# A change to a kernel

A Trainium2 kernel in raw Bass. Each change is traced through the code before it is run; then its result is given, and at the end why.

## The inputs

From the reference program:

~~~python
D_MODEL = 2048
BATCH = 1
SEQ = 256
DEPTH = 1
HEAD_DIM = 128
N_HEADS_TOTAL = D_MODEL // HEAD_DIM
N_HEADS_A = N_HEADS_TOTAL // 2
N_HEADS_B = N_HEADS_TOTAL - N_HEADS_A
DIFF_QK_DIM = HEAD_DIM // 2
WIDTH_A = N_HEADS_A * HEAD_DIM
WIDTH_B = N_HEADS_B * HEAD_DIM
MIX_WIDTH = WIDTH_A + WIDTH_B
IN_PROJ_WIDTH = 3 * WIDTH_A + 3 * WIDTH_B
DILATED_PATTERNS = ((128, 1), (512, 4), (2048, 16))
D_FF = -(-8 * D_MODEL // (3 * 256)) * 256
ROPE_THETA = 10000.0
RMS_EPS = 1e-6
Q_BLOCK = 128
MLSTM_HEADS = 8
MLSTM_QK_DIM = 128
MLSTM_V_DIM = 256
MLSTM_QK_WIDTH = MLSTM_HEADS * MLSTM_QK_DIM
MLSTM_V_WIDTH = MLSTM_HEADS * MLSTM_V_DIM
CHUNK = 64
CONV_WIDTH = D_MODEL
CONV_GROUPS = 16
CONV_K = 3
EPS = 1e-6
SPLIT_WIDTHS = (
    MLSTM_QK_WIDTH, MLSTM_QK_WIDTH,
    MLSTM_V_WIDTH, MLSTM_V_WIDTH, MLSTM_V_WIDTH,
    MLSTM_HEADS, MLSTM_HEADS,
    CONV_WIDTH, CONV_WIDTH, CONV_WIDTH, CONV_WIDTH,
    D_MODEL, D_MODEL,
)
IN_WIDTH = sum(SPLIT_WIDTHS)
def setup_inputs(seed=0):
    out = dict(first_inputs(seed))
    for name, value in second_inputs(seed + 1).items():
        if name != "x":
            out[name + "_2"] = value
    return out
def setup_inputs(seed=0):
    import zlib
    import numpy as np
    out = dict(_drawn_inputs(seed))
    spreads = {}
    factors = {'g_pre_attn': 3.55,
     'g_out_a': 4.558,
     'lambda_q1': 4.378,
     'lambda_k1': 8.0,
     'lambda_q2': 200.0,
     'g_subln_b': 6.363,
     'g_post_attn': 3.449,
     'g_pre_ffn': 2.77,
     'g_post_ffn': 3.972,
     'norm1_w_2': 6.491,
     'b_ada_2': 5.319,
     'headnorm_w_2': 200.0,
     'lambda_k2': 3.005}
    for name, (base, spread) in spreads.items():
        noise = np.random.default_rng([zlib.crc32(name.encode()), seed]).standard_normal(out[name].shape)
        drawn = base * np.exp(spread * noise) if base else spread * noise
        out[name] = __import__('jax').numpy.asarray(drawn.astype(out[name].dtype))
    for name, factor in factors.items():
        out[name] = (out[name] * factor).astype(out[name].dtype)
    return out
~~~

## The kernel

This version passes the check below. Parts that the changes do not touch are left out, as marked.

~~~python
import math
from collections import namedtuple
from contextlib import ExitStack
import numpy as np
import concourse.bass as bass
from concourse import mybir
F32 = mybir.dt.float32
F32R = mybir.dt.float32r
I32 = mybir.dt.int32
ALU = mybir.AluOpType
ACT = mybir.ActivationFunctionType
AX = mybir.AxisListType
RADD = bass.bass_isa.ReduceOp.add
P = 128
D = 2048
S = 256
NT = S // P
NK = D // P
HD = 128
NH = 8
QKD = 64
# ... lines 22 to 29 left out
LAMBDA_INIT = 0.8 - 0.6 * math.exp(0.0)
EPS = 1e-6
BIG = 1e30
SQUARES_BOUND = 3.4028235e38 / 256
RAWS = 4
HLS = 4
# ... lines 36 to 53 left out
EARLY = 3
# ... lines 55 to 57 left out
SUMS = [1, 2, 3, 4, 5, 6, 7, 9, 11, 12]
# ... lines 59 to 117 left out
class Section:
    def __init__(self, plan, name, body, n_iter, groups=0, per_slot_dmas=1):
        self.name, self.body, self.n_iter, self.groups = name, body, n_iter, groups
        self.n_chunks = len(body)
        self.n_halves = 2 * sum(kind == "W" for kind, *_ in body)
        self.n_ada = sum(kind == "A" for kind, *_ in body) // 8
        assert self.n_chunks % RAWS == 0 and self.n_halves % HLS == 0
        self.chunk0, self.half0, self.ada0, self.group0 = plan.chunks, plan.halves, plan.ada, plan.groups
        self.items, half, ada = [], 0, 0
# ... lines 127 to 138 left out
        self.before = list(plan.last)
# ... lines 140 to 146 left out
        plan.last = [self.freed(self.items[j], n - 1) for j in range(self.n_chunks - RAWS, self.n_chunks)]
# ... lines 148 to 151 left out
    def half(self, i, off):
        return self.half0 + i * self.n_halves + off
# ... lines 154 to 166 left out
class Plan:
    def __init__(self):
        self.chunks = self.halves = self.ada = self.groups = 0
        self.landed = [0] * RAWS
        self.last = [None] * RAWS
def first_body():
# ... lines 173 to 179 stand in the diff
            body.append(("A",))
    return body
def ffn_body():
    body = []
# ... lines 184 to 188 left out
def make_plan():
    plan = Plan()
    secs = {}
    def add(name, *a, **k):
        secs[name] = Section(plan, name, *a, **k)
# ... lines 194 to 204 left out
def build(nc, x, c, positions, w_ada, b_ada, g_pre_attn, w_in, g_out_a, lambda_q1, lambda_k1, lambda_q2,
# ... lines 206 to 208 left out
    secs = make_plan()
    ctx = ExitStack()
    with ctx:
# ... lines 212 to 216 left out
        PS = ctx.enter_context(nc.psum_tensor("PS", [P, 8, 512], F32))
        RAW = sb("RAW", [P, RAWS, 2048])
        HI = sb("HI", [P, HLS, 1024], F32R)
        LO = sb("LO", [P, HLS, 1024], F32R)
        XH = sb("XH", [P, NK, S], F32R)
        XL = sb("XL", [P, NK, S], F32R)
        X = sb("X", [P, NT, D])
        IDENT = sb("IDENT", [P, P])
        COL = sb("COL", [P, P])
        COL2 = COL[:, 96:114]
        CACT = sb("CACT", [P, 2, NK])
        MODT = sb("MODT", [64, P])
        SHB = sb("SHB", [P, 64])
        SCALE = sb("SCALE", [P, NK])
        MIXC = sb("MIXC", [P, 2])
# ... lines 232 to 234 left out
        SMALL = sb("SMALL", [P, 224])
        WIFH = sb("WIFH", [P, NK, 16], F32R)
        WIFL = sb("WIFL", [P, NK, 16], F32R)
        POSI = sb("POSI", [P, NT], I32)
# ... lines 239 to 241 left out
        POSF, RSTD, SQ, MEANSQ, ROOT = (SMALL[:, n:n + 2] for n in (0, 2, 4, 6, 8))
        LDOT, LEXP, LAM = SMALL[:, 10:12], SMALL[:, 12:14], SMALL[:, 14:15]
        MCOL = SMALL[:, 16:48].rearrange("p (g u h) -> p g u h", g=2, u=NT)
        MSQ, MROOT = SMALL[:, 48:64], SMALL[:, 64:80]
        HSQ, HROOT = SMALL[:, 80:112], SMALL[:, 112:144]
        DEN_A, DEN_B = SMALL[:, 144:145], SMALL[:, 145:146]
        NEG = lambda sc, n=1: SMALL[:, 146 + sc % 8:146 + sc % 8 + n]
        DEN = lambda sc, n=1: SMALL[:, 154 + sc % 8:154 + sc % 8 + n]
# ... lines 250 to 254 left out
        def region(at, *shape):
            n = int(np.prod(shape))
            assert at + n <= RF, (at, shape)
            v = R[:, at:at + n]
            if len(shape) == 2:
                return v.rearrange("p (a b) -> p a b", a=shape[0])
            if len(shape) == 3:
                return v.rearrange("p (a b c) -> p a b c", a=shape[0], b=shape[1])
            return v
        XN = region(0, NT, D)
        HT = region(4096, 4, 2 * S)
        JUNK = region(6144, 2048)
# ... lines 267 to 270 left out
        INV = region(17024, 96)
        LAMV = region(17120, 4, 64)
        LAMJ = region(17376, 64)
        VO = region(0, NT, 2048)
# ... lines 275 to 280 left out
        GGA = region(10240, 2048)
# ... lines 282 to 289 left out
        COS = region(20224, NT, 96)
        SIN = region(20416, NT, 96)
        OCB = region(20608, 2, HD)
# ... lines 293 to 300 stand in the diff
        V2 = region(4096, NT, 2048)
        YT = region(8192, NK, S)
# ... lines 303 to 316 left out
        GG2 = region(4096, 2048)
        G2 = region(6144, 1024)
# ... lines 319 to 327 stand in the diff
            head_ms head_root mix_rstd mix_ready mix_t mtb_ready part_out wo_sq wo_out y0_ready rows_in
            gg_in gg_ready post_done
            f_silu f_ready f_t xs_hi xs_lo m_in wif_hi wif_lo if_done if_ready if_t neg_f soft_f
# ... lines 331 to 342 left out
            def link(ins):
                count[0] += 1
                ins.then_inc(which, 1)
                eng.wait_ge(which, count[0])
# ... lines 347 to 349 left out
        FIRST_W = [it for it in secs["first"].items if it["kind"] == "W"]
# ... lines 351 to 358 left out
        def bank_of(g):
            return 2 * (g % 2)
# ... lines 361 to 368 left out
        def _(sp):
# ... lines 370 to 388 left out
            def stream(name):
                sec = secs[name]
                def emit(i):
                    for it in sec.items:
                        freed = sec.slot_free(i, it)
                        k = it["what"][0] + 4 * i
                        src = wides[name][bass.ds(now(k * P), P), :]
                        value = now(freed[1])
                        wait(sp, s.lo_ready if freed[0] == "W" else s.ada_step, value)
# ... lines 398 to 411 stand in the diff
                    g, k, _, _ = first_half(2 * n)
                    w, at, k = w_in[0], W_IN_COLS[g], 2 * k
# ... lines 414 to 451 left out
        def _(pool):
# ... lines 453 to 469 left out
            def gate_rows(a, bias, gain, GG, G1):
                for hf in range(2):
                    at = (a - ADA_BY_PE + hf) * 1024
                    cols = slice(hf * 1024, (hf + 1) * 1024)
# ... lines 474 to 495 left out
            for n, v in enumerate((g_pre_attn[0], g_pre_ffn[0], norm1_w_2[0])):
                pool.dma_start(VT[16 * n:16 * n + 16, :], v.rearrange("(t p) -> t p", p=P)).then_inc(s.small_in, 16)
            pool.dma_start(VT[48:96, :], conv_w_2[0].rearrange("j (t p) -> (j t) p", p=P)).then_inc(s.small_in, 16)
            pool.dma_start(VT[96:112, :], headnorm_w_2[0].rearrange("(t p) -> t p", p=P)).then_inc(s.small_in, 16)
            pool.dma_start(VT[112:113, :], g_out_a).then_inc(s.small_in, 16)
# ... lines 501 to 508 stand in the diff
            pool.dma_start(MASKB, k_mask_b).then_inc(s.mask_in, 16)
            pool.wait_ge(s.qk_t, 16)
            pool.dma_start(G_ROW, g_post_attn.to_broadcast([P, D])).then_inc(s.rows_in, 16)
            pool.wait_ge(s.s_done, 24)
            pool.dma_start(B_ROW, b_ada[:, 4096:6144].to_broadcast([P, D])).then_inc(s.rows_in, 16)
            for a in range(ADA_BY_PE, 16):
                reduce_ada(a)
# ... lines 516 to 524 stand in the diff
                .then_inc(s.m_in, 16)
            pool.dma_start(B_IF, b_in_2[0:1, GATES_AT:GATES_AT + 16].to_broadcast([P, 16])).then_inc(s.m_in, 16)
            pool.wait_ge(s.ha_t, 4)
            gate_rows(16, b_ada_2[:, 4096:6144], None, GG2, G2)
            pool.wait_ge(s.gg_ready, 2)
            pool.dma_start(NORMF, normf_w_2[None, :].to_broadcast([P, D])).then_inc(s.normf_in, 16)
        @block.scalar
        def _(act):
            link = chain(act, s.act_chain)
            def hi_half(sec, i, it, hf):
                h = sec.half(i, it["half"] + hf)
                if hf == 0:
                    act.wait_ge(landed[it["slot"]], sec.landed(i, it))
                wait(act, s.half_used, h + 1 - HLS)
                act.activation(HI[:, (it["half"] + hf) % HLS, :], RAW[:, it["slot"], hf * 1024:(hf + 1) * 1024],
                               ACT.Copy).then_inc(s.hi_ready, 1)
            def group_evac(g):
                q, sec = g % 2, secs["ffn"]
                act.wait_ge(s.half_used, sec.half(0, 16 * (g + 1)))
                wait(act, s.f_t, g - 1)
                act.activation(FG[:, q, :].rearrange("p (u n) -> p u n", u=NT),
                               PS[:, 4 * q:4 * q + 4:2, :], ACT.Silu).then_inc(s.f_silu, 1)
            def f_chunks(g):
                q = g % 2
                act.wait_ge(s.f_t, g + 1)
                act.activation(FT[:, 4 * g:4 * g + 4, :],
                               PS[:, 4 * q:4 * q + 2, :].rearrange("p b (k t) -> p (b k) t", t=S),
                               ACT.Copy).then_inc(s.group_out, 1)
            def stream(name):
                sec = secs[name]
# ... lines 555 to 566 stand in the diff
                    if u:
                        act.wait_ge(s.sq_done, squares.done)
                    squares.done += 1
                    act.activation(junk, src_of(u), ACT.Square, accum_out=SQ[:, u:u + 1]).then_inc(s.sq_done, 1)
            squares.done = 0
            def root(v):
                act.wait_ge(s.ms_ready, v + 1)
                act.activation(ROOT, MEANSQ, ACT.Sqrt).then_inc(s.root_ready, 1)
            def root_table():
                act.activation(SMALL[:, 174:175], ONES[:, 0:1], ACT.Sqrt)
            def row_norm(v, ready):
                sec = secs["ffn" if v == 2 else "second"]
                later = [it for it in sec.items if it["kind"] == "W"]
# ... lines 580 to 591 stand in the diff
            def modulate(t, n, at):
# ... lines 593 to 601 left out
                act.activation(XH[:, 2 * n:2 * n + 2, :], HT[:, n % 4, :].rearrange("p (k t) -> p k t", t=S), ACT.Copy)\
# ... lines 603 to 608 stand in the diff
            act.wait_ge(s.rstd_ready, 1)
            act.activation(XN[:, 0, :], X[:, 0, :], ACT.Copy, scale=RSTD[:, 0:1])
            act.activation(XN[:, 1, :], X[:, 1, :], ACT.Copy, scale=RSTD[:, 1:2]).then_inc(s.rows_normed, 1)
            for b in range(4):
# ... lines 613 to 622 stand in the diff
                if n == 0:
# ... lines 624 to 626 left out
                act.activation(XH[:, 2 * n:2 * n + 2, :], XT[:, 2 * n:2 * n + 2, :], ACT.Copy).then_inc(s.xh_ready, 1)
# ... lines 628 to 637 left out
            def unit_exps(e):
                nk = P * (unit(e)[1] + 1)
                act.wait_ge(s.neg_ready, e + 1)
                for sc in (2 * e, 2 * e + 1):
                    act.activation(PX[:, sc % 4, 0:nk], PX[:, sc % 4, 0:nk], ACT.Exp, bias=NEG(sc), scale=-1.0,
                                   accum_out=DEN(sc)).then_inc(s.exp_done, 1)
# ... lines 644 to 659 left out
            def unit_square(e):
                head, u = unit(e)
                act.wait_ge(s.oc_ready, e + 1)
                act.activation(OCB[:, e % 2, :], OCB[:, e % 2, :], ACT.Square, scale=1.0 / 16,
                               accum_out=HSQ[:, 16 * u + NH + head:16 * u + NH + head + 1]).then_inc(s.ssq_done, 1)
            def dilated_exps(i):
                act.wait_ge(s.neg_ready, 16 + i + 1)
                for u in range(NT):
                    sc, nk = 32 + 2 * i + u, P * (u + 1)
                    act.activation(PX[:, sc % 4, 0:nk], PX[:, sc % 4, 0:nk], ACT.Exp, bias=NEG(sc), scale=-1.0,
                                   accum_out=DEN(sc)).then_inc(s.exp_done, 1)
# ... lines 671 to 706 left out
            def mixa_hi(b):
                act.wait_ge(s.half_used, 88 + 2 * b + 2)
                act.wait_ge(s.mix_t, 5 + b)
                act.activation(XH[:, 4 * b:4 * b + 4, :], PS[:, 4:6, :].rearrange("p b (k t) -> p (b k) t", t=S), ACT.Copy,
                               scale=MIXC[:, 0:1]).then_inc(s.xh_ready, 1)
            def part_evac():
# ... lines 713 to 723 stand in the diff
                    qk_evac(*part)
# ... lines 725 to 771 left out
            act.wait_ge(s.mixc_ready, 1)
            act.wait_ge(s.xt_out, 4)
# ... lines 774 to 788 stand in the diff
                modulate(0, n, 32)
            sec = secs["ffn"]
            for it in sec.items:
# ... lines 792 to 794 left out
                for hf in range(2):
# ... lines 796 to 798 left out
                    if h >= 4:
                        hi_half(sec, 0, it, hf)
                    at = h % 16
                    if g and at == 3:
# ... lines 803 to 814 stand in the diff
            def soft_f():
                act.wait_ge(s.neg_f, 1)
                link(act.activation(ROW0, ROW0, ACT.Exp))
# ... lines 818 to 914 left out
            for h in range(HALVES_2 + EVAC):
# ... lines 916 to 922 left out
                if h == 8 * OUT_2:
                    root_table()
                beside(h)
# ... lines 926 to 949 stand in the diff
                for kk in range(4):
                    for u in range(NT):
# ... lines 952 to 983 stand in the diff
                emit(sec.n_iter - 1, True)
            def turn(src):
# ... lines 986 to 1010 left out
            used = [0, 0]
# ... lines 1012 to 1014 left out
            def ada_sum(a, hf):
# ... lines 1016 to 1135 left out
            for h in range(sec.n_halves):
                if h < 96:
                    g, n, start, stop = first_half(h)
                    bank = first_bank(g)
# ... lines 1140 to 1147 left out
                else:
                    g, k = W_OUT_CHUNKS[(h - 96) // 2]
                    n = 2 * k + h % 2
                    bank = 2 if h // 4 in (25, 27, 29) else 0
# ... lines 1152 to 1159 left out
                        pe.wait_ge(s.part_out, 1)
                    if h in (108, 110):
# ... lines 1162 to 1174 stand in the diff
                    continue
                g, k = it["what"]
                q = g % 2
                for hf in range(2):
                    h = it["half"] + hf
                    if k + hf == 0:
# ... lines 1181 to 1187 stand in the diff
                        f_turn(g - 1)
                    if g == 10 and k + hf == 13:
# ... lines 1190 to 1203 stand in the diff
                for k in (2 * pair, 2 * pair + 1):
                    for u in range(NT):
                        rows = slice(u * P, (u + 1) * P)
# ... lines 1207 to 1309 left out
        def _(dve):
# ... lines 1311 to 1314 left out
                dve.tensor_tensor(LO[:, slot, :], RAW[:, it["slot"], hf * 1024:(hf + 1) * 1024],
                                  HI[:, slot, :].bitcast(F32), ALU.subtract).then_inc(s.lo_ready, 1)
# ... lines 1317 to 1347 left out
            def gated(g):
                q = g % 2
                dve.wait_ge(s.f_silu, g + 1)
                v = FG[:, q, :].rearrange("p (u n) -> p u n", u=NT)
                dve.tensor_tensor(v, v, PS[:, 4 * q + 1:4 * q + 4:2, :], ALU.mult).then_inc(s.f_ready, 1)
            def stream(name):
                sec = secs[name]
                def emit(i):
                    for it in sec.items:
                        kk = it["what"][0]
                        k = 4 * i + kk
                        dve.wait_ge(s.xs_hi, k + 1)
# ... lines 1360 to 1365 stand in the diff
                dve.wait_ge(s.sq_done, squares)
# ... lines 1367 to 1376 stand in the diff
                dve.wait_ge(s.mod_ready, n + 4)
            def turned_low(t, n):
                pair = slice(2 * n, 2 * n + 2)
                dve.wait_ge(s.xh_ready, TURNED[t] + n + 1)
                dve.tensor_tensor(XL[:, pair, :], HT[:, n % 4, :].rearrange("p (k t) -> p k t", t=S), XH[:, pair, :].bitcast(F32),
                                  ALU.subtract).then_inc(s.x_ready, 1)
            def rows_and_first_halves(v, squares, t):
# ... lines 1384 to 1411 stand in the diff
                for quarter, dst in ((0.0, SIN), (0.25, COS)):
                    link(dve.tensor_scalar(ANK, ANG, 1.0 / (2 * math.pi), quarter, ALU.mult, ALU.add))
                    link(dve.tensor_scalar(ANK, ANK, ROUND, None, ALU.add))
                    link(dve.tensor_scalar(ANK, ANK, -ROUND, None, ALU.add))
                    link(dve.scalar_tensor_tensor(out=dst, in0=ANK, scalar=-TWO_PI_1, in1=ANG, op0=ALU.mult, op1=ALU.add))
                    for part in (TWO_PI_2, TWO_PI_3):
                        link(dve.scalar_tensor_tensor(out=dst, in0=ANK, scalar=-part, in1=dst, op0=ALU.mult, op1=ALU.add))
# ... lines 1419 to 1424 stand in the diff
            def first_scale(q):
                tiles = slice(4 * q, 4 * q + 4)
                dve.wait_ge(s.ada_sum, SUMS[q])
                v = SHB[:, 0:32].rearrange("p (s k) -> p s k", s=2)[:, :, tiles]
                dve.tensor_tensor(v, v, PS[:, 7, 0:8].rearrange("p (s k) -> p s k", s=2), ALU.add).then_inc(s.ada_out, 1)
                dve.wait_ge(s.ada_out, q + 1)
# ... lines 1431 to 1448 left out
            def rope(i):
# ... lines 1450 to 1454 left out
                half, tab = (QKD // 2, 64) if i < 4 else (HD // 2, 0)
# ... lines 1456 to 1534 left out
            def out_gain(n, g):
# ... lines 1536 to 1541 stand in the diff
                else:
                    dve.tensor_tensor(VO[:, :, cols], PS[:, bank:bank + 2, :], gain, ALU.mult).then_inc(s.wo_out, 1)
            def out_first_group():
                dve.wait_ge(s.half_used, 120)
                dve.wait_ge(s.part_out, 1)
                dve.tensor_tensor(VO[:, :, 0:512], PS[:, 2:4, :], PART, ALU.add).then_inc(s.y0_ready, 1)
            def beside_first(h):
# ... lines 1549 to 1592 left out
                if h == 123:
# ... lines 1594 to 1608 stand in the diff
                    if h < 8 * EARLY and h % (2 * EARLY) < 2:
# ... lines 1610 to 1612 left out
                    split_half(sec, 0, it, hf)
# ... lines 1614 to 1640 stand in the diff
                    ada_chunk(sec, it)
                    continue
                g = it["what"][0]
                for hf in range(2):
# ... lines 1645 to 1649 left out
                    if g and h % 16 == 5:
                        gated(g - 1)
            dve.wait_ge(s.mod_t, 1)
# ... lines 1653 to 1663 stand in the diff
                dve.wait_ge(s.if_done, 1)
                dve.tensor_tensor(GATE_T, PS[:, 4:6, 0:16], B_IF.unsqueeze(1).to_broadcast([P, NT, 16]), ALU.add)\
# ... lines 1666 to 1888 left out
~~~

## The check

Each version is built for the chip and then run in the instruction-level simulator with its race detector on. The run must end, and the outputs must be finite and agree with the reference within bounds. A version can fail by a data race, a semaphore race, a deadlock, NaN or inf, wrong values, a read of memory that it has not written, or a refusal by the build. The simulator fills memory that was never written with NaN and refuses most reads of bytes that still belong to an earlier tile.

## Change 1, to the kernel above

~~~diff
--- before.py
+++ after.py
@@ -173,7 +173,7 @@
     body = [("A",)] * 8
     for q in range(1, 4):
         for g in range(EARLY):
-            body += [("A",)] * (3, 3, 2)[g] + [("W", EARLY * (q - 1) + g)]
+            body += [("A",)] * (1, 3, 4)[g] + [("W", EARLY * (q - 1) + g)]
     for c in range(9, 64):
         body.append(("W", c))
         if c in ADA_BEHIND:
@@ -293,8 +293,7 @@
         OCA = [region(14336 + 256 * n, NT, HD) for n in range(4)]
         GG = region(17024, 2048)
         G1 = region(19072, 1024)
-        POSTT = region(0, 2048)
-        POSTJ = region(2048, 2048)
+        YG = region(0, NT, D)
         FT = region(0, NKF, S)
         FG = region(11264, 2, 1024)
         QK2 = region(0, NT, 2048)
@@ -319,9 +318,10 @@
         NORMF = region(6144, 2048)
         POST2 = region(0, 2, NT, 512)
         JUNK2 = region(8192, 512)
+        SQP = SMALL[:, 170:174].rearrange("p (u n) -> p u n", u=NT)
         SQ2 = SMALL[:, 176:184].rearrange("p (u i) -> p u i", u=NT)
-        names = """small_in c_in c_t x_in cols_t cols_ready mixc_ready cact_ready attn_in mask_in cs_done lam_ready
-            ada_step ada_sum ada_out acc_reduced sum_out mod_in mod_t mod_ready hi_ready lo_ready half_used group_out
+        names = """small_in c_in c_t x_in cols_t cols_ready mixc_ready cact_ready attn_in pos_in mask_in cs_done lam_ready
+            ada_step ada_sum ada_out acc_reduced sum_out mod_in mod_t mod_ready first_rows hi_ready lo_ready half_used group_out
             sq_done ms_ready root_ready rstd_ready rows_normed src_t xt_out pair_t pair_out xh_ready x_ready
             act_chain dve_chain pool_chain qk_out v_out qk_ready
             qk_t qt_ready s_done neg_ready exp_done t_ready scaled attn_ready r_ready pt_t pt_ready pv_done o_done oc_ready ssq_done
@@ -398,14 +398,17 @@
                         sp.dma_start(RAW[:, it["slot"], :], src).then_inc(landed[it["slot"]], 16)
                 looped(sp, sec, emit)
             sp.dma_start(IDENT[:], k_ident).then_inc(s.c_in, 16)
+            sp.dma_start(POSI[:], positions[0].rearrange("(u p) -> p u", p=P)).then_inc(s.pos_in, 16)
+            sp.dma_start(INV, k_inv.to_broadcast([P, 96])).then_inc(s.pos_in, 16)
             for n, v in enumerate((c[0], c_2[0])):
                 sp.dma_start(CT[16 * n:16 * n + 16, :], v.rearrange("(t p) -> t p", p=P)).then_inc(s.c_in, 16)
-            sp.dma_start(X[:], x[0].rearrange("(u p) d -> p u d", p=P)).then_inc(s.x_in, 16)
             sec = secs["first"]
             for it in sec.items:
                 slot_wait(sec, it)
                 if it["kind"] == "A":
                     ada_dma(sec, it)
+                    if it["j"] == 0:
+                        sp.dma_start(X[:], x[0].rearrange("(u p) d -> p u d", p=P)).then_inc(s.x_in, 16)
                     continue
                 n = it["what"][0]
                 if n < 48:
@@ -501,8 +504,6 @@
             pool.dma_start(VT[113:114, :], g_subln_b).then_inc(s.small_in, 16)
             pool.dma_start(MODT[0:32, :], b_ada[0, 0:4096].rearrange("(t p) -> t p", p=P)).then_inc(s.small_in, 16)
             pool.dma_start(MODT[32:64, :], b_ada[0, 6144:10240].rearrange("(t p) -> t p", p=P)).then_inc(s.small_in, 16)
-            pool.dma_start(POSI[:], positions[0].rearrange("(u p) -> p u", p=P)).then_inc(s.attn_in, 16)
-            pool.dma_start(INV, k_inv.to_broadcast([P, 96])).then_inc(s.attn_in, 16)
             for n, v in enumerate((lambda_q1, lambda_k1, lambda_q2, lambda_k2)):
                 pool.dma_start(LAMV[:, n, :], v.to_broadcast([P, QKD])).then_inc(s.attn_in, 16)
             pool.dma_start(MASKA, k_mask_a).then_inc(s.mask_in, 16)
@@ -516,9 +517,9 @@
             load_modulation(12, b_ada_2[0, 0:4096])
             reduce_ada(16)
             reduce_ada(17)
-            pool.wait_ge(s.post_done, 2)
+            pool.wait_ge(s.post_done, 4)
             gate_rows(10, b_ada[:, 10240:12288], g_post_ffn, GG, G1)
-            pool.wait_ge(s.post_done, 4)
+            pool.wait_ge(s.post_done, 8)
             pool.dma_start(MASKM, k_mask_m).then_inc(s.m_in, 16)
             pool.dma_start(SEL[0:MH, :, :], k_sel).then_inc(s.m_in, 16)
             pool.dma_start(WIF, w_in_2[0, :, GATES_AT:GATES_AT + 16].rearrange("(k p) n -> p k n", p=P))\
@@ -555,12 +556,24 @@
                 def emit(i):
                     first = isinstance(i, int) and i == 0
                     for it in sec.items:
-                        k = 4 * i + it["what"][0]
-                        act.wait_ge(s.half_used, sec.half0 if first else sec.half(i, it["half"]) - 6)
-                        act.activation(XH[:, it["what"][0], :], FT[:, bass.ds(k, 1), :].rearrange("p a t -> p (a t)"),
+                        kk = it["what"][0]
+                        k = 4 * i + kk
+                        if first:
+                            act.wait_ge(s.half_used, secs["ffn"].half(0, 160 + kk + 1))
+                            act.wait_ge(s.group_out, 1)
+                        else:
+                            act.wait_ge(s.half_used, sec.half(i, it["half"]) - 6)
+                            act.wait_ge(s.group_out, 11)
+                        act.activation(XH[:, kk, :], FT[:, bass.ds(k, 1), :].rearrange("p a t -> p (a t)"),
                                        ACT.Copy).then_inc(s.xs_hi, 1)
                         for hf in range(2):
+                            if first and kk == 1 and hf == 1:
+                                group_evac(10)
                             hi_half(sec, i, it, hf)
+                        if first and kk == 1:
+                            f_chunks(10)
+                        if first and kk == 3:
+                            root_table()
                 looped(act, sec, emit)
             def squares(src_of, junk):
                 for u in range(NT):
@@ -580,12 +593,13 @@
                 hi_half(sec, 0, later[0], 0)
                 hi_half(sec, 0, later[0], 1)
                 act.wait_ge(s.ms_ready, v)
-                for u in range(NT):
-                    act.wait_ge(s.post_done, ready + u + 1)
-                    if u:
-                        act.wait_ge(s.sq_done, squares.done)
+                for n in range(4):
+                    act.wait_ge(s.post_done, ready + n + 1)
+                    if n > 1:
+                        act.wait_ge(s.sq_done, squares.done - 1)
                     squares.done += 1
-                    act.activation(JUNK, X[:, u, :], ACT.Square, accum_out=SQ[:, u:u + 1]).then_inc(s.sq_done, 1)
+                    u, cols = n // 2, slice(1024 * (n % 2), 1024 * (n % 2) + 1024)
+                    act.activation(JUNK[:, cols], X[:, u, cols], ACT.Square, accum_out=SQP[:, u, n % 2:n % 2 + 1]).then_inc(s.sq_done, 1)
                 root(v)
                 hi_half(sec, 0, later[1], 0)
                 hi_half(sec, 0, later[1], 1)
@@ -603,6 +617,8 @@
                    .then_inc(s.xh_ready, 1)
             act.wait_ge(s.c_t, 1)
             act.activation(CACT[:].rearrange("p a k -> p (a k)"), PS[:, 0, 0:32], ACT.Silu).then_inc(s.cact_ready, 1)
+            act.wait_ge(s.dve_chain, 1)
+            root_table()
             act.wait_ge(s.x_in, 16)
             squares(lambda u: X[:, u, :], JUNKX)
             root(0)
@@ -613,10 +629,11 @@
                 act.wait_ge(s.src_t, b + 1)
                 act.activation(XT[:, 4 * b:4 * b + 4, :], PS[:, 2 * b:2 * b + 2, :].rearrange("p b (k t) -> p (b k) t", t=S),
                                ACT.Copy).then_inc(s.xt_out, 1)
-            act.wait_ge(s.lam_ready, 1)
-            act.activation(SIN, SIN, ACT.Sin).then_inc(s.cs_done, 1)
-            act.activation(COS, COS, ACT.Sin).then_inc(s.cs_done, 1)
-            act.activation(LEXP, LDOT, ACT.Exp).then_inc(s.cs_done, 1)
+            def tables():
+                act.wait_ge(s.lam_ready, 1)
+                act.activation(SIN, SIN, ACT.Sin).then_inc(s.cs_done, 1)
+                act.activation(COS, COS, ACT.Sin).then_inc(s.cs_done, 1)
+                act.activation(LEXP, LDOT, ACT.Exp).then_inc(s.cs_done, 1)
             sec = secs["first"]
             def x_pair(n):
                 act.wait_ge(s.mod_ready, n // 2 + 1)
@@ -713,11 +730,14 @@
                 act.wait_ge(s.half_used, 100)
                 act.activation(PART, PS[:, 0:2, :], ACT.Copy).then_inc(s.part_out, 1)
             def out_squares(n, g, src, used):
-                act.wait_ge(s.half_used, used)
                 if g == 0:
                     act.wait_ge(s.y0_ready, 1)
                 wait(act, s.wo_sq, 2 * n)
                 for u in range(NT):
+                    if g == 3 and u == 0:
+                        act.wait_ge(s.first_rows, 1)
+                    else:
+                        act.wait_ge(s.half_used, used)
                     act.activation(JUNKW[:, u, :], src[:, u, :], ACT.Square, accum_out=SQG[:, u, g:g + 1]).then_inc(s.wo_sq, 1)
             def beside_first(h):
                 if (part := qk_turn_at(h, 4)) is not None:
@@ -774,15 +794,32 @@
             for h in range(sec.n_halves + 4):
                 if 96 <= h < 100:
                     mixb_hi(h - 96)
+                if h == 0:
+                    hi_half(sec, 0, FIRST_W[0], 0)
+                    hi_half(sec, 0, FIRST_W[0], 1)
                 if h < 8 * EARLY and h % (2 * EARLY) < 2:
                     x_pair(first_half(h)[1])
-                if h < sec.n_halves:
+                if 2 <= h < sec.n_halves:
                     hi_half(sec, 0, FIRST_W[h // 2], h % 2)
+                if h == 5:
+                    tables()
                 beside_first(h)
             root(1)
             def post(v, sec):
-                act.wait_ge(s.half_used, sec.half(sec.n_iter, 0))
-                squares(lambda u: PS[:, 4 * u:4 * u + 4, :].rearrange("p c n -> p (c n)"), POSTJ)
+                for u in range(NT):
+                    if u:
+                        act.wait_ge(s.half_used, sec.half(sec.n_iter, 0))
+                    else:
+                        act.wait_ge(s.first_rows, 2)
+                    for n in (1, 0):
+                        if n == 0:
+                            act.wait_ge(s.wo_out, 6 + 2 * u)
+                        if squares.done > 7:
+                            act.wait_ge(s.sq_done, squares.done - 1)
+                        squares.done += 1
+                        act.activation(JUNK[:, 1024 * n:1024 * n + 1024],
+                                       PS[:, 4 * u + 2 * n:4 * u + 2 * n + 2, :].rearrange("p c n -> p (c n)"), ACT.Square,
+                                       accum_out=SQP[:, u, n:n + 1]).then_inc(s.sq_done, 1)
                 root(v)
             row_norm(2, 0)
             for n in range(4):
@@ -803,12 +840,9 @@
                         group_evac(g - 1)
                     if g and at == 13:
                         f_chunks(g - 1)
-            group_evac(10)
-            f_chunks(10)
-            root_table()
             stream("down")
             post(3, secs["down"])
-            row_norm(4, 2)
+            row_norm(4, 4)
             for n in range(4):
                 modulate(1, n, 0)
             sec = secs["second"]
@@ -926,24 +960,20 @@
             root(5)
         @block.tensor
         def _(pe):
-            def products(ready, slot, slot_k, bank_of, first, last):
+            def products(ready, slot, slot_k, bank_of, first, last, rows=range(NT)):
                 pe.wait_ge(s.hi_ready, ready)
-                for u in range(NT):
-                    rows = slice(u * P, (u + 1) * P)
-                    xh, xl = XH[:, slot_k, rows], XL[:, slot_k, rows]
+                for u in rows:
+                    xh, xl = (v[:, slot_k, u * P:(u + 1) * P] for v in (XH, XL))
+                    for x in (xh, xl):
+                        for cc in range(2):
+                            pe.matmul(PS[:, bank_of(u, cc), :], x, HI[:, slot, cc * 512:(cc + 1) * 512],
+                                      start=first and x is xh, stop=False)
+                pe.wait_ge(s.lo_ready, ready)
+                for u in rows:
                     for cc in range(2):
-                        cols, o = slice(cc * 512, (cc + 1) * 512), PS[:, bank_of(u, cc), :]
-                        pe.matmul(o, xh, HI[:, slot, cols], start=first, stop=False)
-                    for cc in range(2):
-                        cols, o = slice(cc * 512, (cc + 1) * 512), PS[:, bank_of(u, cc), :]
-                        pe.matmul(o, xl, HI[:, slot, cols], start=False, stop=False)
-                pe.wait_ge(s.lo_ready, ready)
-                for u in range(NT):
-                    rows = slice(u * P, (u + 1) * P)
-                    for cc in range(2):
-                        cols, o = slice(cc * 512, (cc + 1) * 512), PS[:, bank_of(u, cc), :]
-                        m = pe.matmul(o, XH[:, slot_k, rows], LO[:, slot, cols], start=False, stop=last)
-                m.then_inc(s.half_used, 1)
+                        m = pe.matmul(PS[:, bank_of(u, cc), :], XH[:, slot_k, u * P:(u + 1) * P],
+                                      LO[:, slot, cc * 512:(cc + 1) * 512], start=False, stop=last)
+                return m
             def f_turn(g):
                 q = g % 2
                 pe.wait_ge(s.f_ready, g + 1)
@@ -952,32 +982,56 @@
                         m = pe.transpose(PS[:, 4 * q + kk // 2, (kk % 2) * S + u * P:(kk % 2) * S + (u + 1) * P],
                                          FG[:, q, u * 512 + kk * P:u * 512 + (kk + 1) * P], IDENT[:])
                 m.then_inc(s.f_t, 1)
-            def narrow(sec, h, n, bank, start, stop):
+            def narrow(sec, h, n, bank, start, stop, us=range(NT)):
                 pe.wait_ge(s.hi_ready, sec.half(0, h) + 1)
                 for kk in range(2):
                     hi = HI[:, h % HLS, kk * 512:(kk + 1) * 512]
-                    for u in range(NT):
+                    for u in us:
                         rows = slice(u * P, (u + 1) * P)
                         pe.matmul(PS[:, bank + u, :], XH[:, 2 * n + kk, rows], hi, start=start and kk == 0, stop=False)
                         pe.matmul(PS[:, bank + u, :], XL[:, 2 * n + kk, rows], hi, start=False, stop=False)
                 pe.wait_ge(s.lo_ready, sec.half(0, h) + 1)
                 for kk in range(2):
                     lo = LO[:, h % HLS, kk * 512:(kk + 1) * 512]
-                    for u in range(NT):
+                    for u in us:
                         m = pe.matmul(PS[:, bank + u, :], XH[:, 2 * n + kk, u * P:(u + 1) * P], lo, start=False,
                                       stop=stop and kk == 1)
-                m.then_inc(s.half_used, 1)
+                if 1 in us:
+                    m.then_inc(s.half_used, 1)
+                return m
             def stream(name):
                 sec = secs[name]
                 def emit(i, last_pass=False):
                     first = isinstance(i, int) and i == 0
-                    for it in sec.items:
+                    if first:
+                        for k in range(2):
+                            pe.wait_ge(s.xs_lo, k + 1)
+                            for hf in range(2):
+                                products(sec.half(0, 2 * k + hf) + 1, 2 * k + hf, k, lambda u, cc: 4 * u + 2 * hf + cc, k == 0, False, (1,))
+                            if k == 0:
+                                f_turn(10)
+                        pe.wait_ge(s.group_out, 11)
+                        for k in range(2):
+                            for hf in range(2):
+                                products(sec.half(0, 2 * k + hf) + 1, 2 * k + hf, k, lambda u, cc: 4 * u + 2 * hf + cc, k == 0, False, (0,))\
+                                    .then_inc(s.half_used, 1)
+                    for it in sec.items[2 if first else 0:]:
                         k = it["what"][0]
+                        pe.wait_ge(s.xs_lo, 4 * i + k + 1)
+                        if last_pass and k == 3:
+                            for u in range(NT):
+                                for hf in range(2):
+                                    h = it["half"] + hf
+                                    m = products(sec.half(i, h) + 1, h % HLS, k, lambda u, cc: 4 * u + 2 * hf + cc, False, True, (u,))
+                                    if u == 1:
+                                        m.then_inc(s.half_used, 1)
+                                if u == 0:
+                                    m.then_inc(s.first_rows, 1)
+                            continue
                         for hf in range(2):
                             h = it["half"] + hf
-                            if hf == 0:
-                                pe.wait_ge(s.xs_lo, 4 * i + k + 1)
-                            products(sec.half(i, h) + 1, h % HLS, k, lambda u, cc: 4 * u + 2 * hf + cc, k == 0 and first, k == 3 and last_pass)
+                            products(sec.half(i, h) + 1, h % HLS, k, lambda u, cc: 4 * u + 2 * hf + cc, False, k == 3 and last_pass)\
+                                .then_inc(s.half_used, 1)
                 emit(0)
                 with pe.Fori(1, sec.n_iter - 1) as i:
                     emit(i)
@@ -1162,13 +1216,17 @@
                         pe.wait_ge(s.x_ready, 13 if h == 108 else 14)
                     if h in (116, 120):
                         pe.wait_ge(s.wo_out, 1 if h == 116 else 2)
-                narrow(sec, h, n, bank, start, stop)
+                if h == sec.n_halves - 2:
+                    narrow(sec, h, n, bank, start, stop, (0,))
+                    narrow(sec, h + 1, n + 1, bank, False, True, (0,)).then_inc(s.first_rows, 1)
+                narrow(sec, h, n, bank, start, stop, (1,) if h >= sec.n_halves - 2 else range(NT))
                 beside_first(h)
             pe.wait_ge(s.ada_out, SUMS[-1])
-            pe.wait_ge(s.wo_out, 4)
-            pe.wait_ge(s.rows_normed, 2)
+            pe.wait_ge(s.wo_out, 5)
             for n in range(4):
+                pe.wait_ge(s.rows_normed, 2 + (n > 0))
                 turn_pair(0, n)
+            pe.wait_ge(s.rows_normed, 4)
             sec = secs["ffn"]
             for it in sec.items:
                 if it["kind"] != "W":
@@ -1181,7 +1239,8 @@
                         wait(pe, s.group_out, g - 1)
                     if h < 16 and h % 2 == 0:
                         pe.wait_ge(s.x_ready, TURNED[0] + h // 2 + 1)
-                    products(sec.half(0, h) + 1, h % HLS, k + hf, lambda u, cc: 4 * q + 2 * u + cc, k + hf == 0, k + hf == NK - 1)
+                    products(sec.half(0, h) + 1, h % HLS, k + hf, lambda u, cc: 4 * q + 2 * u + cc, k + hf == 0, k + hf == NK - 1)\
+                        .then_inc(s.half_used, 1)
                     if h in (1, 3, 5, 7):
                         turn_pair(0, 4 + h // 2)
                     if k + hf == 9 and g:
@@ -1190,14 +1249,14 @@
                         pe.wait_ge(s.mod_in, 32)
                         pe.wait_ge(s.f_ready, 10)
                         pe.transpose(PS[:, 6, 0:64], MODT[:, :], IDENT[0:64, 0:64]).then_inc(s.mod_t, 1)
-            f_turn(10)
-            pe.wait_ge(s.group_out, 11)
+            pe.wait_ge(s.group_out, 10)
             pe.wait_ge(s.mod_ready, 6)
             stream("down")
-            pe.wait_ge(s.post_done, 4)
-            pe.wait_ge(s.rows_normed, 3)
+            pe.wait_ge(s.post_done, 8)
             for n in range(4):
+                pe.wait_ge(s.rows_normed, 5 + (n > 0))
                 turn_pair(1, n)
+            pe.wait_ge(s.rows_normed, 7)
             sec = secs["second"]
             def gate_columns(pair):
                 pe.wait_ge(s.wif_lo, 1)
@@ -1360,6 +1419,8 @@
                         dve.tensor_tensor(XL[:, kk, :], FT[:, bass.ds(k, 1), :].rearrange("p a t -> p (a t)"),
                                           XH[:, kk, :].bitcast(F32), ALU.subtract).then_inc(s.xs_lo, 1)
                         for hf in range(2):
+                            if isinstance(i, int) and i == 0 and kk == 1 and hf == 1:
+                                gated(10)
                             split_half(sec, i, it, hf)
                 looped(dve, sec, emit)
             def rstd(v, squares):
@@ -1367,10 +1428,19 @@
                 dve.tensor_scalar(MEANSQ, SQ, 1.0 / D, EPS, ALU.mult, ALU.add).then_inc(s.ms_ready, 1)
                 dve.wait_ge(s.root_ready, v + 1)
                 link(dve.reciprocal(RSTD, ROOT))
-            def normed_rows(v, squares):
-                rstd(v, squares)
-                dve.tensor_scalar(XN[:, 0, :], X[:, 0, :], RSTD[:, 0:1], None, ALU.mult)
-                dve.tensor_scalar(XN[:, 1, :], X[:, 1, :], RSTD[:, 1:2], None, ALU.mult).then_inc(s.rows_normed, 1)
+            def normed_rows(cols):
+                for u in range(NT):
+                    m = dve.tensor_scalar(XN[:, u, cols], X[:, u, cols], RSTD[:, u:u + 1], None, ALU.mult)
+                m.then_inc(s.rows_normed, 1)
+            def residual_rows():
+                for n in range(4):
+                    u, cols = n // 2, slice(1024 * (n % 2), 1024 * (n % 2) + 1024)
+                    src = VO if residual_rows.done == 0 else YG
+                    dve.scalar_tensor_tensor(out=X[:, u, cols], in0=src[:, u, cols], scalar=RSTD[:, u:u + 1], in1=X[:, u, cols],
+                                             op0=ALU.mult, op1=ALU.add).then_inc(s.post_done, 1)
+                residual_rows.done += 4
+                dve.wait_ge(s.post_done, residual_rows.done)
+            residual_rows.done = 0
             def modulation(n, at):
                 dve.scalar_tensor_tensor(out=SCALE[:], in0=SHB[:, at:at + 16], scalar=1.0, in1=COL[:, 16 * n:16 * n + 16],
                                          op0=ALU.add, op1=ALU.mult).then_inc(s.mod_ready, 1)
@@ -1384,28 +1454,35 @@
                 later = [it for it in secs["second" if t else "ffn"].items if it["kind"] == "W"]
                 sec = secs["second" if t else "ffn"]
                 split_half(sec, 0, later[0], 0)
-                normed_rows(v, squares)
+                dve.wait_ge(s.sq_done, squares)
+                link(dve.tensor_reduce(SQ, SQP, AX.X, ALU.add))
+                rstd(v, squares)
+                normed_rows(slice(0, 256))
+                normed_rows(slice(256, 1024))
                 split_half(sec, 0, later[0], 1)
+                turned_low(t, 0)
+                normed_rows(slice(1024, 2048))
                 split_half(sec, 0, later[1], 0)
-                turned_low(t, 0)
                 split_half(sec, 0, later[1], 1)
                 for n in range(1, 4):
                     turned_low(t, n)
             link(dve.memset(ONES[:], 1.0))
-            dve.wait_ge(s.cols_t, 2)
-            dve.tensor_copy(COL[:, 0:114], PS[:, 1, 0:114]).then_inc(s.cols_ready, 1)
-            dve.tensor_copy(SHB[:], PS[:, 2, 0:64]).then_inc(s.cols_ready, 1)
-            dve.wait_ge(s.cols_ready, 2)
-            dve.tensor_copy(MIXC[:, 0:1], COL2[:, 16:17])
-            dve.tensor_scalar(MIXC[:, 1:2], COL2[:, 17:18], 1.0 - LAMBDA_INIT, None, ALU.mult).then_inc(s.mixc_ready, 1)
-            dve.wait_ge(s.sq_done, 2)
-            dve.tensor_scalar(MEANSQ, SQ, 1.0 / D, EPS, ALU.mult, ALU.add).then_inc(s.ms_ready, 1)
-            dve.wait_ge(s.root_ready, 1)
-            dve.reciprocal(RSTD, ROOT).then_inc(s.rstd_ready, 1)
             dve.wait_ge(s.cact_ready, 1)
             sec = secs["first"]
+            def first_columns():
+                dve.wait_ge(s.cols_t, 2)
+                dve.tensor_copy(COL[:, 0:114], PS[:, 1, 0:114]).then_inc(s.cols_ready, 1)
+                dve.tensor_copy(SHB[:], PS[:, 2, 0:64]).then_inc(s.cols_ready, 1)
+                dve.wait_ge(s.cols_ready, 2)
+                dve.tensor_copy(MIXC[:, 0:1], COL2[:, 16:17])
+                dve.tensor_scalar(MIXC[:, 1:2], COL2[:, 17:18], 1.0 - LAMBDA_INIT, None, ALU.mult).then_inc(s.mixc_ready, 1)
+            def first_rstd():
+                dve.wait_ge(s.sq_done, 2)
+                dve.tensor_scalar(MEANSQ, SQ, 1.0 / D, EPS, ALU.mult, ALU.add).then_inc(s.ms_ready, 1)
+                dve.wait_ge(s.root_ready, 1)
+                dve.reciprocal(RSTD, ROOT).then_inc(s.rstd_ready, 1)
             def angles():
-                dve.wait_ge(s.attn_in, 96)
+                dve.wait_ge(s.pos_in, 32)
                 link(dve.tensor_copy(POSF, POSI[:]))
                 for u in range(NT):
                     link(dve.tensor_scalar(ANG[:, u, :], INV, POSF[:, u:u + 1], None, ALU.mult))
@@ -1419,6 +1496,8 @@
                     if quarter:
                         link(dve.tensor_scalar(dst, dst, math.pi / 2, None, ALU.add))
                     link(dve.tensor_scalar(dst, dst, 3.1415925, -3.1415925, ALU.min, ALU.max))
+            def lambdas():
+                dve.wait_ge(s.attn_in, 64)
                 link(dve.tensor_tensor_reduce(LAMJ, LAMV[:, 0, :], LAMV[:, 1, :], 1.0, 0.0, ALU.mult, ALU.add, LDOT[:, 0:1]))
                 dve.tensor_tensor_reduce(LAMJ, LAMV[:, 2, :], LAMV[:, 3, :], 1.0, 0.0, ALU.mult, ALU.add, LDOT[:, 1:2])\
                    .then_inc(s.lam_ready, 1)
@@ -1536,6 +1615,11 @@
                 cols = slice(512 * g, 512 * g + 512)
                 gain = GGA[:, cols].unsqueeze(1).to_broadcast([P, NT, 512])
                 bank = 2 if g == 1 else 0
+                if g == 3:
+                    for u in range(NT):
+                        dve.wait_ge(s.wo_sq, 2 * n + 1 + u)
+                        dve.tensor_tensor(VO[:, u, cols], PS[:, bank + u, :], GGA[:, cols], ALU.mult).then_inc(s.wo_out, 1)
+                    return
                 dve.wait_ge(s.wo_sq, 2 * n + 2)
                 if g == 0:
                     dve.tensor_tensor(VO[:, :, cols], VO[:, :, cols], gain, ALU.mult).then_inc(s.wo_out, 1)
@@ -1594,15 +1678,24 @@
                     out_first_group()
                 if h == 125:
                     out_gain(2, 0)
+                if h == 129:
+                    dve.wait_ge(s.ada_out, SUMS[-1])
+                    dve.wait_ge(s.xh_ready, 8)
+                    modulation(1, 48)
                 if h == 132:
                     out_gain(3, 3)
             for it in sec.items:
                 if it["kind"] == "A":
                     ada_chunk(sec, it)
+                    if it["j"] == 0:
+                        angles()
+                        first_columns()
+                    if it["j"] == 1:
+                        first_rstd()
                     if it["j"] == 8:
                         first_scale(0)
-                    if it["j"] == 9:
-                        angles()
+                    if it["j"] == 12:
+                        lambdas()
                     continue
                 for hf in range(2):
                     h = it["half"] + hf
@@ -1614,27 +1707,13 @@
                     beside_first(h)
             for h in range(sec.n_halves, sec.n_halves + 5):
                 beside_first(h)
-            def residual(n):
-                dve.wait_ge(s.gg_ready, n)
-                for u in range(NT):
-                    y = PS[:, 4 * u:4 * u + 4, :].rearrange("p c n -> p (c n)")
-                    link(dve.scalar_tensor_tensor(out=POSTT, in0=y, scalar=RSTD[:, u:u + 1], in1=GG,
-                                                  op0=ALU.mult, op1=ALU.mult))
-                    dve.tensor_tensor(X[:, u, :], X[:, u, :], POSTT, ALU.add).then_inc(s.post_done, 1)
-                    dve.wait_ge(s.post_done, 2 * n + u + 1)
-            dve.wait_ge(s.ada_out, SUMS[-1])
-            dve.wait_ge(s.xh_ready, 8)
-            modulation(1, 48)
-            dve.wait_ge(s.wo_out, 4)
+            dve.wait_ge(s.wo_out, 5)
             link(dve.tensor_reduce(SQ, SQG, AX.X, ALU.add))
             dve.tensor_scalar(MEANSQ, SQ, 1.0 / D, EPS, ALU.mult, ALU.add).then_inc(s.ms_ready, 1)
             dve.wait_ge(s.root_ready, 2)
             link(dve.reciprocal(RSTD, ROOT))
-            for u in range(NT):
-                dve.scalar_tensor_tensor(out=X[:, u, :], in0=VO[:, u, :], scalar=RSTD[:, u:u + 1], in1=X[:, u, :],
-                                         op0=ALU.mult, op1=ALU.add).then_inc(s.post_done, 1)
-            dve.wait_ge(s.post_done, 2)
-            rows_and_first_halves(2, 4, 0)
+            residual_rows()
+            rows_and_first_halves(2, 6, 0)
             sec = secs["ffn"]
             for it in sec.items:
                 if it["kind"] == "A":
@@ -1653,11 +1732,25 @@
             link(dve.tensor_copy(SHB[:], PS[:, 6, 0:64]))
             link(dve.tensor_tensor(SHB[:, 0:32], SHB[:, 0:32], SHB[:, 32:64], ALU.add))
             modulation(2, 16)
-            gated(10)
             stream("down")
-            rstd(3, 6)
-            residual(1)
-            rows_and_first_halves(4, 8, 1)
+            dve.wait_ge(s.gg_ready, 1)
+            for u in range(NT):
+                if u:
+                    dve.wait_ge(s.half_used, secs["down"].half(secs["down"].n_iter, 0))
+                else:
+                    dve.wait_ge(s.first_rows, 2)
+                for n in range(2):
+                    cols = slice(1024 * n, 1024 * n + 1024)
+                    if n:
+                        dve.wait_ge(s.sq_done, 7 + 2 * u)
+                    dve.tensor_tensor(YG[:, u, cols], PS[:, 4 * u + 2 * n:4 * u + 2 * n + 2, :].rearrange("p c n -> p (c n)"),
+                                      GG[:, cols], ALU.mult).then_inc(s.wo_out, 1)
+            dve.wait_ge(s.wo_out, 9)
+            dve.wait_ge(s.sq_done, 10)
+            link(dve.tensor_reduce(SQ, SQP, AX.X, ALU.add))
+            rstd(3, 10)
+            residual_rows()
+            rows_and_first_halves(4, 14, 1)
             sec = secs["second"]
             def add_gate_bias():
                 dve.wait_ge(s.m_in, 64)
~~~

### Trace

1. Inventory, in diff order.
- `first_body`: the A counts before each early W go from (3,3,2) to (1,3,4).
- `YG = region(0, NT, D)` replaces POSTT/POSTJ. `SQP` is SMALL 170:174. New semaphores are `pos_in` and `first_rows`.
- SP takes POSI and INV, and x is issued after ada chunk 0. Pool drops two attn_in loads and waits post_done 4 and 8.
- ACT: the down stream absorbs `group_evac(10)`, `f_chunks(10)` and `root_table`. Squares run in 1024-column halves, `tables()` moves to h==5, W0's hi halves come before `x_pair`, and out_squares(g=3) is split by row.
- PE: `products` and `narrow` take row subsets, the down start and end are reordered, and rows_normed waits are staged.
- DVE: `normed_rows(cols)`, `residual_rows`, a split `out_gain` g=3, moved first_* pieces, and a YG multiply.

2. Early body. Each q block still holds 8 A and 3 W, so the chunk total is unchanged. The order is j0..7, j8, W0, j10..12, W1, j14..17, W2, j19, W3. Could a modulation sum now be late? j8 still precedes W0, and j17 still precedes W2, so sets of eight close before the same W as before. `first_scale(0)` stays at j==8, ahead of W0.

3. Start of ACT and DVE. ACT waits dve_chain 1, which `link(dve.memset(ONES...))` supplies before DVE waits cact_ready. ACT's `root(0)` needs ms_ready 1 from `first_rstd` at j==1, and that needs sq_done 2 from ACT's squares, which need no ms_ready, so there is no cycle. Does the transpose of XN overwrite banks 1 and 2 before COL and SHB are copied? `first_columns` (j0) precedes `first_rstd` (j1), and ACT's XN waits rstd_ready, so the copies come first. pos_in is 2x16=32; attn_in keeps 4x16=64. Whether ANG/ANK or the ada accumulator overlaps JUNKX stands in left-out lines.

4. `tables()` at h==5 waits lam_ready from j==12. DVE reaches j12 after split W0, whose hi halves (h=0,1) ACT has already issued. W0 in ACT needs its RAW slot, freed by earlier A steps on DVE that do not wait for ACT beyond cact_ready and sq/root. It runs through.

5. End of first: 64 W give 128 halves. At h=126 PE runs rows 0 of 126 and 127 (bank 0), increments first_rows to 1, then rows 1 of 126 and 127 (bank 1), each incrementing half_used since `1 in us`. ACT 127 needs only half_used 124, so the early need for hi/lo 128 is met. ACT squares bank 0 after first_rows 1 while PE writes bank 1. DVE's u=0 waits wo_sq 7, u=1 waits wo_sq 8. wo_out totals 3+2=5, matching both waits of 5.

6. `modulation(1, 48)` at h==129 waits ada_out 12 and xh_ready 8. The last ada_out increments are in left-out lines; every printed one is earlier. It keeps its place before `modulation(2, 16)`, so the mod_ready order holds.

7. First residual. post_done reaches 4. ACT squares take values 3..6: n=2 waits sq_done 3, n=3 waits 4, which are the previous writers of the same JUNK half. DVE expects 6. XN overlays VO, but DVE waits post_done 4 before writing it. rows_normed goes 1, then 2 (cols 0:256), 3 (to 1024), 4 (rest). PE turns pair 0 at 2, pairs 1..3 at 3, the rest at 4. Is there a cycle through `turned_low(t, 0)` before the third part? It needs only pair 0, turned at rows_normed 2, and ACT's hi of later[1], which needs halves already used. No cycle.

8. Entry of down, ACT. For kk=0..3, XH[kk] is written after half_used ffn 161..164. Half 160+kk is the last reader of XH[kk] and XL[kk], and DVE's XL follows xs_hi. FT chunks 0..3 need group_out 1. Hi halves into slots 0,1,2 wait half_used half0-3, -2, -1. Then `group_evac(10)` waits half0 and reads banks 0,2; slot 3 follows; `f_chunks(10)` follows.

9. Entry of down, PE. After group_out 10, banks 4..7 are free of group 9, and mod_ready 6 covers the SHB read of bank 6. k=0 rows 1 writes banks 4..7 with start. `f_turn(10)` needs f_ready 11; DVE issues `gated(10)` after splitting slot 2, and `gated(10)` needs f_silu 11, issued after ACT's slot 2. PE's k=0 needs only slots 0,1. The chain is acyclic. k=1 rows 1 uses slots 2,3; then group_out 11 lets rows 0 write banks 0..3, whose readers have finished. half_used rises by 4 only after both rows have read each slot, and XH reuse at i=1 waits half0+2.

10. Start flags. `first and x is xh` starts each (u,hf,cc) bank once at k=0, and XL then accumulates. Later passes use False. This respects the Trainium skill's PSUM page, where a starting matmul clears the bits over its bank and quadrants: one group lives in each bank.

11. Exit of down. With k=3 last, rows 0 of both halves then first_rows 2, then rows 1 with two half_used increments. ACT squares banks 2,3 (sq_done 7) while DVE multiplies 0,1 (wo_out 6). ACT then takes 0,1 after wo_out 6, and DVE takes 2,3 after sq_done 7. For u=1: ACT 6,7 (9), DVE 4,5 (wo_out 8), ACT waits 8, DVE waits 9. There is no shared bank at one time. The totals are sq_done 10 and wo_out 9, as waited.

12. JUNK reuse in `post`: done=6 and 7 skip the wait; those halves' older writers passed sq_done 6 on DVE long before first_rows 2. done=8 waits 7, done=9 waits 8. Does YG or JUNK land on live FT (columns 0..11263)? first_rows 2 follows xs_lo 44, which follows xs_hi 44, so all FT reads are over.

13. Second residual: post_done 5..8, sq_done 11..14, rows_normed 5,6,7, all matching. GG is loaded after post_done 4 and read after gg_ready 1. YG is y*GG and is then scaled by RSTD, the same product as before. root_table writes column 174, just beyond SQP's 173.

14. Helper callers. `narrow` still increments by itself. `products` no longer does; its printed callers add `.then_inc`. Any caller in left-out PE lines is not visible, nor are hidden absolute counts of sq_done in the second half.

15. Weighing. No printed line gives a fault. The riskiest new access is YG and JUNK over FT together with the split bank reads at the end of down, closed by `pe.wait_ge(s.xs_lo, 4 * i + k + 1)` before first_rows and by the wo_out/sq_done pairs. The remaining risk is unseen overlaps of the moved start work. The forecast is a pass.

Verdict before the run: it passes the check (chance of passing: 82 in 100).

### Result

The version passed the check.

## Why change 1 passed

A near version failed with a data race:

~~~text
PsumBankConflict: PSUM bank conflict (core 0): Activation READ(PS) and the earlier DVE READ(PS) both use PSUM bank 0, partitions 0-31, and nothing orders them: the earlier instruction is DVE instruction #598 and engine Activation is only synchronized with DVE instructions through #595.
Prior Instruction I-17425 : DVE TensorTensor wait:S[first_rows]>=1 out=[dt.float32@R_set+1536:[[20880, 128], [1, 512]]] in=[dt.float32@PS_set:[[4096, 128], [1, 512]], dt.float32@R_set+11776:[[20880, 128], [1, 512]]] op=AluOpType.mult  update:S[wo_out]++1
[cut]
~~~

From that version to this one:

~~~diff
--- before.py
+++ after.py
@@ -810,10 +810,15 @@
                     if u:
                         act.wait_ge(s.half_used, sec.half(sec.n_iter, 0))
-                        act.wait_ge(s.sq_done, squares.done)
                     else:
                         act.wait_ge(s.first_rows, 2)
-                    squares.done += 1
-                    act.activation(JUNK, PS[:, 4 * u:4 * u + 4, :].rearrange("p c n -> p (c n)"), ACT.Square,
-                                   accum_out=SQ[:, u:u + 1]).then_inc(s.sq_done, 1)
+                    for n in (1, 0):
+                        if n == 0:
+                            act.wait_ge(s.wo_out, 6 + 2 * u)
+                        if squares.done > 7:
+                            act.wait_ge(s.sq_done, squares.done - 1)
+                        squares.done += 1
+                        act.activation(JUNK[:, 1024 * n:1024 * n + 1024],
+                                       PS[:, 4 * u + 2 * n:4 * u + 2 * n + 2, :].rearrange("p c n -> p (c n)"), ACT.Square,
+                                       accum_out=SQP[:, u, n:n + 1]).then_inc(s.sq_done, 1)
                 root(v)
             row_norm(2, 0)
@@ -1613,10 +1618,6 @@
                 if g == 3:
                     for u in range(NT):
-                        if u:
-                            dve.wait_ge(s.half_used, 128)
-                        else:
-                            dve.wait_ge(s.first_rows, 1)
+                        dve.wait_ge(s.wo_sq, 2 * n + 1 + u)
                         dve.tensor_tensor(VO[:, u, cols], PS[:, bank + u, :], GGA[:, cols], ALU.mult).then_inc(s.wo_out, 1)
-                    dve.wait_ge(s.wo_sq, 2 * n + 2)
                     return
                 dve.wait_ge(s.wo_sq, 2 * n + 2)
@@ -1739,10 +1740,16 @@
                 else:
                     dve.wait_ge(s.first_rows, 2)
-                m = dve.tensor_tensor(YG[:, u, :], PS[:, 4 * u:4 * u + 4, :].rearrange("p c n -> p (c n)"), GG, ALU.mult)
-            m.then_inc(s.wo_out, 1)
-            dve.wait_ge(s.wo_out, 6)
-            rstd(3, 8)
+                for n in range(2):
+                    cols = slice(1024 * n, 1024 * n + 1024)
+                    if n:
+                        dve.wait_ge(s.sq_done, 7 + 2 * u)
+                    dve.tensor_tensor(YG[:, u, cols], PS[:, 4 * u + 2 * n:4 * u + 2 * n + 2, :].rearrange("p c n -> p (c n)"),
+                                      GG[:, cols], ALU.mult).then_inc(s.wo_out, 1)
+            dve.wait_ge(s.wo_out, 9)
+            dve.wait_ge(s.sq_done, 10)
+            link(dve.tensor_reduce(SQ, SQP, AX.X, ALU.add))
+            rstd(3, 10)
             residual_rows()
-            rows_and_first_halves(4, 12, 1)
+            rows_and_first_halves(4, 14, 1)
             sec = secs["second"]
             def add_gate_bias():
~~~

The deciding rule comes from the Trainium skill's PSUM page and matches the message. ScalarE and VectorE may not access one bank in the same quadrant at once, even if both only read.

The change splits the last output group by row, so both engines want bank 0 as soon as row half 0 is finished. ACT's square waits `first_rows` 1. DVE's gain multiply waits `dve.wait_ge(s.wo_sq, 2 * n + 1 + u)`, which for n=3 is 7, then 8. ACT's two squares raise `wo_sq` from 6 to exactly those values, so DVE reads bank 0 while ACT may read bank 1.

The near version had `dve.wait_ge(s.first_rows, 1)` there. Its message shows that multiply: wait `S[first_rows]>=1`, output at R+1536, which is `VO[:, 0, 1536:2048]`, and gain at 11776 = 10240+1536, group 3 of `GGA`. The Activation read is not printed in full; it is likely the u=0 square in `out_squares`.

The end of `down` held the same hazard: both engines read banks 0 to 3 after `first_rows` 2. The printed message does not report that race. Now ACT takes the pairs in order (1, 0) and DVE in order 0, 1, with `wo_out` 6 and 8 and `sq_done` 7 and 9 between them.

The trace in hindsight. The forecast was right. Step 5 decided it at bank 0 with `wo_sq` 7 and 8; step 11 did the same for the end of `down`, and its totals, `sq_done` 10 and `wo_out` 9, recount correctly.

Two statements are too wide, both in step 14. The first is "`narrow` still increments by itself". The code has `if 1 in us`, so the two calls with `(0,)` raise no `half_used`, as step 5 had used. The second is that the printed callers of `products` add `.then_inc`. The row-1 calls at the start of `down` add none, and the row-0 calls in its last pass raise no `half_used`; only the second of those raises `first_rows`. Each half is still counted once, by the call for its other row, as steps 9 and 11 say.

Step 15 quotes the `xs_lo` wait, which closes only the FT overlap; the pairs it adds close the bank reads.

Steps 3, 6 and 14 left doubts on omitted lines: ANG/ANK against JUNKX, the last `ada_out` increments, and other callers and counts. The pass settles these for the simulator only; nothing was run on a chip.

To carry over. When a change lets two engines read the same matmul result earlier, by row or by half, check each PSUM bank for a wait from one reader to the other, not only from the matmul to each. Recount the semaphore values at every such handover.
